# A change to a kernel

A Trainium2 kernel in raw Bass. Each change is traced through the code before it is run; then its result is given, and at the end why.

## The inputs

From the reference program:

~~~python
D_MODEL = 1024
BATCH = 1
SEQ = 512
DEPTH = 1
CHUNK = 64
S5_WIDTH = 512
S5_GROUP = 16
S5_GROUPS = S5_WIDTH // S5_GROUP
S5_STATE = 64
DT_MIN = 1e-3
DT_MAX = 1e-1
MLA_HEADS = 8
QK_NOPE = 64
QK_ROPE = 32
V_HEAD = 64
Q_LORA = 384
KV_LORA = 256
ROPE_THETA = 10000.0
Q_BLOCK = 128
SGU_WIDTH = 512
SGU_GROUPS = 4
SGU_CHUNK = 128
N_BRANCH = 3
BRANCH_WIDTH = 512
FF_HIDDEN = -(-8 * D_MODEL // (3 * 256)) * 256
DEEPNORM_ALPHA = (2 * DEPTH) ** 0.25
DEEPNORM_BETA = (8 * DEPTH) ** -0.25
LN_EPS = 1e-5
RMS_EPS = 1e-6
NEG_INF = -1e30
IN_WIDTHS = (S5_WIDTH, Q_LORA, KV_LORA, QK_ROPE, SGU_WIDTH, SGU_WIDTH, N_BRANCH * D_MODEL)
IN_OFFSETS = tuple(int(o) for o in np.cumsum(IN_WIDTHS)[:-1])
IN_WIDTH = sum(IN_WIDTHS)
_first_inputs = first_inputs
_narrow_inputs = first_inputs
DEPTH_2 = 2
N_MIXERS = 2
N_ATTN_LAYERS = (DEPTH_2 + 1) // 2
N_MLSTM_LAYERS = DEPTH_2 // 2
DIL_CONFIGS = ((128, 1), (512, 4), (2048, 16))
N_GROUPS = len(DIL_CONFIGS)
ATTN_HEADS = 8
def setup_inputs(seed=0):
    out = dict(first_inputs(seed))
    for name, value in second_inputs(seed + 1).items():
        if name != "x":
            out[name + "_2"] = value
    return out
def setup_inputs(seed=0):
    import zlib
    import numpy as np
    out = dict(_drawn_inputs(seed))
    spreads = {}
    factors = {'s5_b_glu': 8.0,
     'attn_norm_2': 8.0,
     'attn_w_in_2': 8.0,
     'attn_w_out_2': 8.0,
     'mlstm_norm_2': 64.0,
     'mlstm_w_in_2': 64.0,
     'mlstm_conv_w_2': 200.0,
     'mlstm_conv_b_2': 200.0,
     'mlstm_ig_bias_2': 200.0,
     'mlstm_fg_bias_2': 200.0,
     'mlstm_head_gain_2': 200.0,
     'mlstm_w_out_2': 64.0,
     'ffn_norm_2': 8.0,
     'ffn_w_in_2': 8.0,
     'ffn_w_out_2': 8.0}
    for name, (base, spread) in spreads.items():
        noise = np.random.default_rng([zlib.crc32(name.encode()), seed]).standard_normal(out[name].shape)
        drawn = base * np.exp(spread * noise) if base else spread * noise
        out[name] = jnp.asarray(drawn.astype(out[name].dtype))
    for name, factor in factors.items():
        out[name] = (out[name] * factor).astype(out[name].dtype)
    return out
~~~

## The kernel

This version passes the check below. Parts that the changes do not touch are left out, as marked.

~~~python
from contextlib import ExitStack
import numpy as np
import concourse.bass as bass
from concourse import mybir
F32 = mybir.dt.float32
F32R = mybir.dt.float32r
I32 = mybir.dt.int32
ALU = mybir.AluOpType
ACT = mybir.ActivationFunctionType
AX = mybir.AxisListType
P = 128
SEQ = 512
TB = SEQ // P
D = 1024
KD = D // P
FF = 2816
FFH = FF // P // 2
UNIT = 12 * P
N_RAW, N_SPLIT = 4, 2
ADA_COLS = 256
ALPHA = 2.0 ** 0.25
LN_EPS, RMS_EPS = 1e-5, 1e-6
NEG = -1e30
MLA_SCALE = float(96) ** -0.5
ATT_SCALE = float(128) ** -0.5
MAGIC = 1.5 * 2.0 ** 23
QUARTER = 1.5707962
TWO_PI = 6.283185
RUNS = [("w_proj", 8, 18), ("w_mla_v", 8, 1), ("w_mla_head", 5, 8), ("w_merge_a", 12, 16), ("w_glu", 8, 2),
# ... lines 30 to 36 left out
FIRST = {}
_u = 0
for _name, _size, _count in RUNS:
    FIRST[_name] = _u
    _u += _count
COLS = {}
# ... lines 43 to 49 left out
N_COLS = _c
SWAP16 = [(i + 16) % 32 for i in range(32)]
RES = {"mix": 0, "ff0": 1, "att": 3, "ff1": 4, "ml": 6, "ff2": 7}
SQ = {"ln0": 0, "ln1": 1, "att": 2, "ff1": 3, "ml": 4, "ff2": 5, "final": 6}
H_SPLIT = {"mix": 8, "ff0": 16, "att": 24, "ff1": 32, "ml": 40, "head": 48, "ff2": 56}
ML_AT = [0, 512, 896, 1152]
CONSTS = 2
ARENA = 99 * 1024
EXP_MAX = 88.0
PI_IN = 3.1415925
TURN = (6.28125, 1.9340515e-3, 1.2556552e-6)
def arena_base(nc, name="arena"):
    return nc.sbuf_base - ARENA
def pick(a, i):
    if isinstance(i, int):
        return a[:, i, :]
    return a[:, bass.ds(i, 1), :].rearrange("p a b -> p (a b)")
def col(a, i):
    return a[:, i:i + 1] if isinstance(i, int) else a[:, bass.ds(i, 1)]
def two_blocks(nc, t, out):
    ctx = ExitStack()
    with ctx:
        def sb(name, shape, dt=F32):
            return ctx.enter_context(nc.sbuf_tensor(name, shape, dt))
        def bank(name, n=1):
            return ctx.enter_context(nc.psum_tensor(name, [P, n * 512], F32))
        class Sems(dict):
            def __missing__(self, name):
                self[name] = ctx.enter_context(nc.semaphore(name))
                return self[name]
        S = Sems()
# ... lines 81 to 90 left out
        eps_rms = sb("eps_rms", [P, 1])
        ident = sb("ident", [P, P])
        ones = sb("ones", [P, P])
        rstd = sb("rstd", [P, SEQ])
        ln_cols = sb("ln_cols", [P, 4, 8])
        colv = sb("colv", [P, TB])
        ta = sb("ta", [P, SEQ])
        tb = sb("tb", [P, SEQ])
        sq = [sb(f"sq{i}", [P, SEQ]) for i in range(2)]
# ... lines 100 to 102 left out
        arena = ctx.enter_context(nc.sbuf_tensor("arena", [P, ARENA // 4], F32))
        arena_at = arena_base(nc)
        def at(kb, name, shape, dt=F32):
            n = 4 * int(np.prod(shape[1:]))
            assert kb * 1024 + n <= ARENA, name
            return nc.alloc_sbuf_tensor_at(name, shape, dt, offset=arena_at + int(kb * 1024))
        y_sgu = [at(8 * i, f"y_sgu{i}", [P, 4, SEQ], F32R) for i in range(2)]
        y_mla = [at(16 + 8 * i, f"y_mla{i}", [P, 4, SEQ], F32R) for i in range(2)]
        y_s5 = [at(32 + 8 * i, f"y_s5{i}", [P, 4, SEQ], F32R) for i in range(2)]
        proj = at(48, "proj", [P, 14, SEQ])
        vnat = at(76, "vnat", [P, TB, 512])
        ada_raw = [at((0, 8, 48, 56)[i], f"ada_raw{i}", [P, 8, ADA_COLS]) for i in range(4)]
        ada_sum = at(16, "ada_sum", [P, 48 * P])
        c_in = at(40, "c_in", [P, 8])
        c_act = at(41, "c_act", [P, 8])
        cqn = [at(32 + 6 * i, f"cqn{i}", [P, 3, SEQ], F32R) for i in range(2)]
        ckvn = [at(76 + 4 * i, f"ckvn{i}", [P, 2, SEQ], F32R) for i in range(2)]
        v_mla = at(68, "v_mla", [P, TB, 512])
        q_t = [at(44, "q_t", [P, SEQ]), sq[0]]
        k_t = [at(46, "k_t", [P, SEQ]), at(58, "k_t1", [P, SEQ])]
        cs_mla = at(84, "cs_mla", [P, SEQ])
        mla_mask = at(86, "mla_mask", [P, SEQ])
        rot_sum = at(88, "rot_sum", [P, P])
        v_h = rstd[:].rearrange("p (b n) -> p b n", b=TB)
        m_p = [at(89.5 + 2 * i, f"m_p{i}", [P, SEQ]) for i in range(2)]
        m_pt = [at(93.5 + 2 * i, f"m_pt{i}", [P, SEQ]) for i in range(2)]
        m_st = at(97.5, "m_st", [P, 3, 8])
        sgu_rows = at(84, "sgu_rows", [P, 4, 512])
        sgu_w = at(92, "sgu_w", [P, 4, P])
        bst = at(94, "bst", [P, TB, 6])
        mv = at(94.25, "mv", [P, TB, 2])
        sgu_r = at(94.5, "sgu_r", [P, TB])
        s5_b = at(48, "s5_b", [P, 2, 4, P])
        s5_c = at(52, "s5_c", [P, 2, 16, 32])
        s5_in = at(56, "s5_in", [P, 3, 16])
        s5_k = at(56.25, "s5_k", [P, 20, 16])
        s5_bs = at(32, "s5_bs", [P, 2, P])
        s5_cs = at(33, "s5_cs", [P, 2, 4, 32])
        s5_us = at(34, "s5_us", [P, SEQ])
# ... lines 142 to 146 left out
        s5_gi = [at(72 + 2 * i, f"s5_gi{i}", [P, SEQ]) for i in range(2)]
        s5_hr = at(58, "s5_hr", [P, SEQ])
        s5_hi = at(96, "s5_hi", [P, SEQ])
        s5_half = at(94, "s5_half", [P, SEQ])
        tidx = ta
        z = [at(48 + 20 * i, f"z{i}", [P, 4, SEQ], F32R) for i in range(2)]
        merged = [at(48 + 16 * i, f"merged{i}", [P, KD, SEQ], F32R) for i in range(2)]
        sig = [at(76 + 2 * i, f"sig{i}", [P, SEQ]) for i in range(2)]
        partial = at(80, "partial", [P, KD, SEQ])
        u_hi = at(0, "u_hi", [P, FFH, SEQ], F32R)
        u_lo = at(22, "u_lo", [P, FFH, SEQ], F32R)
        ff_s = at(44, "ff_s", [P, SEQ])
# ... lines 159 to 198 left out
        ba, bb, bc, bd = bab[:, 0:512], bab[:, 512:1024], bcd[:, 0:512], bcd[:, 512:1024]
        be = bank("be")
        bf = bank("bf")
        nat = [ba, bb, bc, bd]
        def by_residue(a):
            return a.rearrange("p (r l) -> p l r", r=4)
        block = ctx.enter_context(nc.Block())
        def wait(eng, name, value):
            if isinstance(value, int):
                if value > 0:
                    eng.wait_ge(S[name], value)
            else:
                eng.wait_ge(S[name], value)
                if eng is not nc.tensor and eng is not nc.sync:
                    eng.nop(nofuse=True)
        def peeled(eng, n, body):
            body(0)
            if n > 1:
                with eng.Fori(1, n) as i:
                    body(i)
# ... lines 219 to 339 left out
        def _(pe):
            def cols_mm(dst, slot, kb, xs, k0=0, used=True, split_after=None, between=None):
# ... lines 342 to 350 left out
                if used:
                    mm.then_inc(S["units_used"], 1)
                return mm
            def rows_mm(slot, ks, width, xs, first, last, used=True):
                for j, k in enumerate(ks):
                    blk = slice(j * width, (j + 1) * width)
                    for b in range(TB):
                        tok = slice(b * P, (b + 1) * P)
                        dst = nat[b][:, 0:width]
                        pe.matmul(dst, xs[0][:, k, tok], w_hi[slot][:, blk], start=first and j == 0, stop=False)
                        pe.matmul(dst, xs[1][:, k, tok], w_hi[slot][:, blk], start=False, stop=False)
                        mm = pe.matmul(dst, xs[0][:, k, tok], w_lo[slot][:, blk], start=False,
                                       stop=last and j == len(ks) - 1)
                mm.then_inc(S["units_used"], 1)
            def ready(u):
                pe.wait_ge(S["units_split"], u + 1)
# ... lines 367 to 415 left out
            def proj_pair(i):
                for s in range(2):
                    ready(i * 2 + s)
                    wait(pe, "proj_out", i * 2 + (s - 1))
                    cols_mm(g[s], s, 8, (h_hi, h_lo), split_after=0 if isinstance(i, int) and s == 0 else None)
            peeled(pe, 7, proj_pair)
            for u in range(4):
                ready(14 + u)
                rows_mm(u % 2, (2 * u, 2 * u + 1), 512, (h_hi, h_lo), u == 0, u == 3)
            pe.wait_ge(S["ada_used"], 24)
            pe.wait_ge(S["ada_1"], 1)
            for n in range(16, 48):
                mm = pe.matmul(be[:, n:n + 1], ada_sum[:, n * P:(n + 1) * P], ones[:, 0:1], start=True, stop=True)
            mm.then_inc(S["ada_mm"], 1)
            pe.wait_ge(S["vnat_done"], 1)
            pe.wait_ge(S["sgu_wmask"], 1)
            pe.wait_ge(S["vnat_read"], 1)
            for q in range(4):
                for n in range(TB):
                    mm = pe.matmul(nat[q][:, n * P:(n + 1) * P], vnat[:, n, q * P:(q + 1) * P], sgu_w[:, q, :],
                                   start=True, stop=True)
                mm.then_inc(S["sgu_mm"], 1)
            for n, (dst, src) in enumerate(((bf, ta), (be, tb))):
                pe.wait_ge(S["mla_sq"], n + 1)
                if n == 1:
                    pe.wait_ge(S["ada_2"], 1)
                pe.matmul(dst[:], ones[:], src[:], start=True, stop=True).then_inc(S["mla_sum"], 1)
            pe.wait_ge(S["kpe_cs"], 1)
            pe.wait_ge(S["proj_out"], 14)
            pe.matmul(g[0], rot_sum[:], m_p[0][:], start=True, stop=True).then_inc(S["kpe_mm"], 1)
            ready(18)
            pe.wait_ge(S["ckv_split"], 1)
            pe.wait_ge(S["sgu_out"], 4)
            rows_mm(0, (0, 1), 512, ckvn, True, True)
            pe.wait_ge(S["cq_split"], 1)
            pe.wait_ge(S["kpe_read"], 1)
            pe.wait_ge(S["v_mla_out"], 1)
            def mla_in(h, p):
                ready(h + FIRST["w_mla_head"])
                wait(pe, "mla_q_out", h)
                wait(pe, "mla_k_out", h)
                slot = (FIRST["w_mla_head"] + p) % 2
                cols_mm(g[0], slot, 3, cqn, 0, used=False)
                cols_mm(g[1], slot, 2, ckvn, 3)
# ... lines 460 to 719 left out
        def _(act):
# ... lines 721 to 729 left out
            def const(dst, name):
                act.dma_start(dst, t[name]).then_inc(S["consts"], 16)
            act.dma_start(c_in[:], t["c"]).then_inc(S["c_landed"], 16)
            for dst, name in ((cols[:], "cols"), (ident[:], "ident")):
                const(dst, name)
            act.dma_start(sgu_rows[:], t["sgu_rows"].partition_broadcast(P)).then_inc(S["sgu_consts"], 16)
            act.dma_start(sgu_w[:], t["sgu_w"]).then_inc(S["sgu_consts"], 16)
            wait(act, "c_landed", 16)
            act.activation(c_act[:], c_in[:], ACT.Silu).then_inc(S["c_act"], 1)
            high_parts(0)
            def proj_pair(i):
                for s in range(2):
                    wait(act, "units_used", i * 2 + (s + 1))
                    act.activation(pick(proj, i * 2 + s), g[s], ACT.Identity,
                                   bias=col(cols, i * 2 + (COLS["b_proj"] + s))).then_inc(S["proj_out"], 1)
            peeled(act, 7, proj_pair)
            wait(act, "vnat_read", 1)
            act.activation(vnat[:].rearrange("p a b -> p (a b)"), vnat[:].rearrange("p a b -> p (a b)"),
                           ACT.Gelu_apprx_tanh).then_inc(S["vnat_gelu"], 1)
            act.drain()
            act.activation(proj[:, 10:14, :].rearrange("p a b -> p (a b)"), proj[:, 10:14, :].rearrange("p a b -> p (a b)"),
                           ACT.Gelu_apprx_tanh).then_inc(S["usgu_gelu"], 1)
            wait(act, "fills", 1)
            wait(act, "sgu_stats", 1)
            act.activation(sgu_r[:], mv[:, :, 1], ACT.Sqrt, bias=eps_ln[:]).then_inc(S["sgu_std"], 1)
            wait(act, "sgu_out", 4)
            for dst, name in ((cs_mla, "cs_mla"), (mla_mask, "mla_mask"), (rot_sum, "rot_sum")):
                act.dma_start(dst[:], t[name]).then_inc(S["mla_consts"], 16)
            for n, (src, width) in enumerate(((bf, 384), (be, 256))):
                wait(act, "mla_sum", n + 1)
                act.activation(sq[n][:], src[:], ACT.Sqrt, scale=1.0 / width, bias=eps_rms[:]).then_inc(S["mla_std"], 1)
            wait(act, "cq_split", 1)
            wait(act, "ckv_split", 1)
            for dst, name in ((s5_in, "s5_in"), (s5_c, "s5_c"), (s5_b, "s5_b"), (tidx, "tidx")):
                act.dma_start(dst[:], t[name]).then_inc(S["s5_consts"], 16)
            wait(act, "kpe_mm", 1)
            for k in k_t:
                act.activation(k[64:128, :], g[0][64:128, :], ACT.Copy)
            act.drain().then_inc(S["kpe_read"], 1)
            wait(act, "s5_consts", 64)
            act.activation(s5_k[:, 0, :], s5_in[:, 2, :], ACT.Exp).then_inc(S["s5_dt"], 1)
            wait(act, "s5_lrdt", 1)
            act.activation(s5_k[:, 3, :], s5_k[:, 1, :], ACT.Exp).then_inc(S["s5_mag"], 1)
            wait(act, "s5_phase", 1)
            act.activation(s5_k[:, 8, :], s5_k[:, 7, :], ACT.Sin, scale=TWO_PI)
            act.activation(s5_k[:, 9, :], s5_k[:, 7, :], ACT.Sin, scale=TWO_PI / 2)
            act.drain().then_inc(S["s5_trig"], 1)
            wait(act, "units_used", 19)
            for b in range(TB):
                act.activation(v_mla[:, b, :], nat[b], ACT.Copy)
            act.drain().then_inc(S["v_mla_out"], 1)
            def mla_pair(i):
                for p in range(2):
                    wait(act, "units_used", i * 2 + (FIRST["w_mla_head"] + p + 1))
                    wait(act, "mla_scores", i * 8)
                    act.activation(k_t[p][0:64, :], g[1][0:64, :], ACT.Copy).then_inc(S["mla_k_out"], 1)
                if isinstance(i, int):
                    wait(act, "s5_folded", 1)
                wait(act, "mla_values", i * 8)
                act.activation(v_h, v_mla[:, :, slice(0, P) if isinstance(i, int) else bass.ds(i * P, P)], ACT.Copy)\
                   .then_inc(S["mla_v_out"], 1)
                def expo(b, p):
                    e, n = i * 8 + (2 * b + p), (b + 1) * P
                    wait(act, "mla_scored", e + 1)
                    act.activation(m_p[p][:, 0:n], m_p[p][:, 0:n], ACT.Exp, scale=-1.0, bias=m_st[:, 0, 2 * b + p:2 * b + p + 1],
                                   accum_out=m_st[:, 1, 2 * b + p:2 * b + p + 1]).then_inc(S["mla_exp"], 1)
                def copy(b, p):
                    e, n = i * 8 + (2 * b + p), (b + 1) * P
                    wait(act, "mla_turned", e + 1)
                    wait(act, "mla_values", e - 1)
                    act.activation(m_pt[p][:, 0:n], [bc, bd][p][:, 0:n], ACT.Copy).then_inc(S["mla_pt"], 1)
                expo(0, 0)
                expo(0, 1)
                for b in range(4):
                    for p in range(2):
                        copy(b, p)
                        if b < 3:
                            expo(b + 1, p)
            peeled(act, 4, mla_pair)
            wait(act, "mla_o", 4)
            wait(act, "s5_folded", 1)
            u0 = FIRST["w_merge_a"]
            def k_col(r, n):
# ... lines 813 to 956 left out
            def expo(a, r):
                wait(act, "att_scored", a * 4 + (r + 1))
                act.activation(a_p[r % 2][:], a_p[r % 2][:], ACT.Exp, scale=-1.0, bias=a_st[:, r:r + 1],
                               accum_out=a_st[:, 4 + r:5 + r]).then_inc(S["att_exp"], 1)
# ... lines 961 to 1069 left out
        def _(v):
            def split(hi, lo, src):
                v.tensor_copy(hi, src)
                v.drain()
                v.tensor_tensor(lo, src, hi, ALU.subtract)
            def c1(name, k=0):
                return cols[:, COLS[name] + k:COLS[name] + k + 1]
# ... lines 1077 to 1081 left out
            wait(v, "c_act", 1)
            def ada_chunk(n, s, landed):
                wait(v, f"ada_landed{s}", landed)
                dst = ada_sum[:, n * ADA_COLS:(n + 1) * ADA_COLS] if isinstance(n, int) else ada_sum[:, bass.ds(n * ADA_COLS, ADA_COLS)]
                v.tensor_scalar(dst, ada_raw[s][:, 0, :], c_act[:, 0:1], None, ALU.mult)
                for k in range(1, 8):
                    v.drain()
                    last = v.scalar_tensor_tensor(dst, ada_raw[s][:, k, :], c_act[:, k:k + 1], dst, ALU.mult, ALU.add)
                last.then_inc(S["ada_used"], 1)
# ... lines 1091 to 1095 left out
            v.tensor_scalar(ada[:, 8:16], ada[:, 8:16], 1.0, None, ALU.add).then_inc(S["ada_1"], 1)
# ... lines 1097 to 1111 left out
            def modulated(shift, scale, after):
                split_input(lambda k, dst: v.tensor_scalar(dst, x[:, k, :], ada[:, scale + k:scale + k + 1],
                                                           ada[:, shift + k:shift + k + 1], ALU.mult, ALU.add), after)
            modulated(0, 8, 0)
            with v.Fori(4, 12) as i:
                for s in range(2):
                    ada_chunk(i * 2 + s, s, i * 16 - 16)
            wait(v, "sgu_consts", 32)
            wait(v, "units_used", 18)
            for b in range(TB):
                v.tensor_tensor(vnat[:, b, :], nat[b], sgu_rows[:, 0, :], ALU.add)
            v.drain().then_inc(S["vnat_read"], 1)
            v.memset(sgu_w[64:128, :, 0:64], 0.0)
            v.drain().then_inc(S["sgu_wmask"], 1)
            wait(v, "ada_mm", 2)
            v.tensor_tensor(ada[:, 16:48], be[:, 16:48], cols[:, COLS["b_ada"] + 16:COLS["b_ada"] + 48], ALU.add)
            v.drain()
            v.tensor_scalar(ada[:, 16:24], ada[:, 16:24], 1.0, None, ALU.add)
# ... lines 1130 to 1216 left out
            def scale_x():
                for k in range(KD):
                    v.tensor_scalar(x[:, k, :], x[:, k, :], ALPHA, None, ALU.mult)
                v.drain()
            scale_x()
            wait(v, "usgu_gelu", 1)
            for q in range(4):
                wait(v, "sgu_mm", q + 1)
                v.tensor_tensor(ta[:].rearrange("p (n i) -> p n i", n=TB), nat[q].rearrange("p (n i) -> p n i", n=TB),
                                sgu_rows[:, 3, q * P:(q + 1) * P].unsqueeze(1).to_broadcast([P, TB, P]), ALU.add)
                v.drain()
                v.tensor_tensor(tb[:], ta[:], proj[:, 10 + q, :], ALU.mult)
                v.drain()
                split(y_sgu[0][:, q, :], y_sgu[1][:, q, :], tb[:])
                v.drain().then_inc(S["sgu_out"], 1)
            for n, (k0, k1, dst) in enumerate(((0, 3, ta), (3, 5, tb))):
                v.tensor_tensor(dst[:], proj[:, k0, :], proj[:, k0, :], ALU.mult)
                v.drain()
                for k in range(k0 + 1, k1):
                    v.tensor_tensor(rstd[:], proj[:, k, :], proj[:, k, :], ALU.mult)
                    v.drain()
                    v.tensor_tensor(dst[:], dst[:], rstd[:], ALU.add)
                    v.drain()
                v.drain().then_inc(S["mla_sq"], 1)
            wait(v, "mla_consts", 48)
            v.tensor_tensor(m_p[0][:], proj[:, 5, :], cs_mla[:], ALU.mult)
            v.drain().then_inc(S["kpe_cs"], 1)
            for n, (k0, k1, dst, name) in enumerate(((0, 3, cqn, "q_norm"), (3, 5, ckvn, "kv_norm"))):
                wait(v, "mla_std", n + 1)
                v.reciprocal(sq[n][:], sq[n][:])
                v.drain()
                for k in range(k0, k1):
                    v.scalar_tensor_tensor(rstd[:], proj[:, k, :], c1(name, k - k0), sq[n][:], ALU.mult, ALU.mult)
                    v.drain()
                    split(dst[0][:, k - k0, :], dst[1][:, k - k0, :], rstd[:])
                    v.drain()
                v.drain().then_inc(S[("cq_split", "ckv_split")[n]], 1)
            K = lambda r: s5_k[:, r, :]
            def ts(dst, a, s1, s2, op0, op1=None):
                v.tensor_scalar(dst, a, s1, s2, op0, op1) if op1 else v.tensor_scalar(dst, a, s1, None, op0)
                v.drain()
            def tt(dst, a, c, op):
                v.tensor_tensor(dst, a, c, op)
                v.drain()
# ... lines 1261 to 1263 left out
                for n, part in enumerate(TURN):
                    v.scalar_tensor_tensor(dst, k, -part, a if n == 0 else dst, ALU.mult, ALU.add)
                    v.drain()
            wait(v, "s5_dt", 1)
            tt(K(1), s5_in[:, 0, :], K(0), ALU.mult)
            v.drain().then_inc(S["s5_lrdt"], 1)
            tt(K(2), s5_in[:, 1, :], K(0), ALU.mult)
# ... lines 1271 to 1274 left out
            ts(K(11), K(7), -1.25 * 2.0 ** -15, 768.0, ALU.add, ALU.add)
            ts(K(11), K(11), -768.0, None, ALU.add)
            tt(K(12), K(7), K(11), ALU.subtract)
            wait(v, "s5_trig", 1)
            wait(v, "s5_mag", 1)
            tt(K(10), K(9), K(9), ALU.mult)
            ts(K(10), K(10), -2.0, 1.0, ALU.mult, ALU.add)
# ... lines 1282 to 1306 left out
            tt(cr, cr, w3(tb), ALU.subtract)
            ts(ci, w3(rstd), -1.0, None, ALU.mult)
            v.drain().then_inc(S["s5_folded"], 1)
            def mla_pair(i):
                for p in range(2):
                    wait(v, "units_used", i * 2 + (FIRST["w_mla_head"] + p + 1))
                    wait(v, "mla_scores", i * 8)
                    v.tensor_tensor(q_t[p][:], g[0], cs_mla[:], ALU.mult).then_inc(S["mla_q_out"], 1)
                def score(b, p):
                    e, n = i * 8 + (2 * b + p), (b + 1) * P
                    wait(v, "mla_scores", e + 1)
                    wait(v, "mla_turned", e - 1)
                    v.tensor_tensor_reduce(m_p[p][:, 0:n], [ba, bb][p][:, 0:n], mla_mask[:, SEQ - n:SEQ],
                                           -MLA_SCALE, 3e38, ALU.add, ALU.min, m_st[:, 0, 2 * b + p:2 * b + p + 1])\
                     .then_inc(S["mla_scored"], 1)
                def norm(b, p):
                    e, n = i * 8 + (2 * b + p), (b + 1) * P
                    wait(v, "mla_exp", e + 1)
                    r = m_st[:, 2, 2 * b + p:2 * b + p + 1]
                    v.reciprocal(r, m_st[:, 1, 2 * b + p:2 * b + p + 1])
                    v.drain()
                    v.tensor_scalar(m_p[p][:, 0:n], m_p[p][:, 0:n], r, None, ALU.mult).then_inc(S["mla_norm"], 1)
                for b in range(4):
                    score(b, 0)
                    score(b, 1)
                    norm(b, 0)
                    norm(b, 1)
                wait(v, "mla_values", i * 8 + 8)
                hi, lo = (pick(y, i) for y in y_mla)
                v.tensor_copy(hi, be[:])
                v.drain()
                v.tensor_tensor(lo, be[:], hi, ALU.subtract)
                v.drain().then_inc(S["mla_o"], 1)
            peeled(v, 4, mla_pair)
            def s5_tile(n, j):
                c_r, c_i, r, i = rstd[:], tb[:], s5_gr[j % 2][:], s5_gi[j % 2][:]
                cs, sn = s5_cos[j % 2][:], s5_sin[j % 2][:]
# ... lines 1344 to 1369 left out
            def gated(n, j, tile):
                wait(v, "gate_sig", n + 1)
                if j % 2 == 0:
                    v.tensor_tensor(tile, sig[0][:], be[:], ALU.mult).then_inc(S["gate_mul"], 1)
                else:
                    v.drain()
                    v.tensor_tensor(rstd[:], sig[1][:], bf[:], ALU.mult).then_inc(S["gate_mul"], 1)
                    v.drain()
                    v.tensor_tensor(tile, tile, rstd[:], ALU.add)
                    v.drain()
            def s5_y(c):
                wait(v, "s5_y", c * 4 + 4)
                u = pick(proj, c + 6)
                v.scalar_tensor_tensor(u, u, col(cols, c + COLS["s5_d"]), bc, ALU.mult, ALU.add)\
                 .then_inc(S["s5_y_read"], 1)
            def s5_chunk(it):
                for j in range(4):
                    n = it * 4 + j
                    s5_tile(n, j)
                    if not (isinstance(n, int) and n == 0):
                        gated(n - 1, (j - 1) % 4, pick(partial, it * 2 + (-1, 0, 0, 1)[j]))
                        if j == 0:
                            s5_y(it - 1)
            peeled(v, 4, s5_chunk)
            s5_y(3)
            gated(15, 3, partial[:, 7, :])
            for n in range(4):
                wait(v, "s5_gelu", n + 1)
                split(z[0][:, n, :], z[1][:, n, :], proj[:, 6 + n, :])
# ... lines 1399 to 1405 left out
            def merge_two(i):
                for s in range(2):
                    k = i * 2 + s
                    wait(v, "gate_sig", i * 2 + (17 + s))
                    v.tensor_tensor(ta[:], sq[s][:], nat[s], ALU.mult).then_inc(S["gate_mul"], 1)
                    v.drain()
                    tt(ta[:], ta[:], pick(partial, k), ALU.add)
                    split(pick(merged[0], k), pick(merged[1], k), ta[:])
                    v.drain().then_inc(S["merged"], 1)
            peeled(v, 4, merge_two)
# ... lines 1416 to 1460 left out
            def score(a, r):
                wait(v, "att_scores", a * 4 + (r + 1))
                wait(v, "att_turned", a * 4 + (r - 1))
                v.tensor_tensor_reduce(a_p[r % 2][:], bab[:, 0:768], att_mask[:, r, :], -ATT_SCALE, 3e38, ALU.add,
                                       ALU.min, a_st[:, r:r + 1]).then_inc(S["att_scored"], 1)
            def norm(a, r):
                wait(v, "att_exp", a * 4 + (r + 1))
                v.reciprocal(a_st[:, 8 + r:9 + r], a_st[:, 4 + r:5 + r])
                v.drain()
                v.tensor_scalar(a_p[r % 2][:], a_p[r % 2][:], a_st[:, 8 + r:9 + r], None, ALU.mult)\
                 .then_inc(S["att_norm"], 1)
# ... lines 1472 to 1598 left out
def _cols(v):
    return v.reshape(-1, P).T
# ... lines 1601 to 1648 left out
    def put(name, a):
        c[:, COLS[name]:COLS[name] + a.shape[1]] = a
# ... lines 1651 to 1715 left out
def kernel(**inputs):
# ... lines 1717 to 1720 left out
    t = {k[3:]: nc.dram_tensor(k, a.shape, mybir.dt.from_np(a.dtype), kind="ExternalInput").ap() for k, a in arrays.items()}
    out = nc.dram_tensor("out_x", (P, KD, SEQ), F32, kind="ExternalOutput").ap()
# ... lines 1723 to 1727 left out
~~~

## The check

Each version is built for the chip and then run in the instruction-level simulator with its race detector on. The run must end, and the outputs must be finite and agree with the reference within bounds. A version can fail by a data race, a semaphore race, a deadlock, NaN or inf, wrong values, a read of memory that it has not written, or a refusal by the build. The simulator fills memory that was never written with NaN and refuses most reads of bytes that still belong to an earlier tile.

## Change 1, to the kernel above

~~~diff
--- before.py
+++ after.py
@@ -92,6 +92,9 @@
         ident = sb("ident", [P, P])
         ones = sb("ones", [P, P])
         rstd = sb("rstd", [P, SEQ])
+        c_in = sb("c_in", [P, 8])
+        c_act = sb("c_act", [P, 8])
+        m_st = sb("m_st", [P, 3, 8])
         ln_cols = sb("ln_cols", [P, 4, 8])
         colv = sb("colv", [P, TB])
         ta = sb("ta", [P, SEQ])
@@ -110,32 +113,29 @@
         y_mla = [at(16 + 8 * i, f"y_mla{i}", [P, 4, SEQ], F32R) for i in range(2)]
         y_s5 = [at(32 + 8 * i, f"y_s5{i}", [P, 4, SEQ], F32R) for i in range(2)]
         proj = at(48, "proj", [P, 14, SEQ])
-        vnat = at(76, "vnat", [P, TB, 512])
+        vnat = at(0, "vnat", [P, TB, 512])
         ada_raw = [at((0, 8, 48, 56)[i], f"ada_raw{i}", [P, 8, ADA_COLS]) for i in range(4)]
-        ada_sum = at(16, "ada_sum", [P, 48 * P])
-        c_in = at(40, "c_in", [P, 8])
-        c_act = at(41, "c_act", [P, 8])
+        ada_sum = at(16, "ada_sum", [P, 32 * P])
         cqn = [at(32 + 6 * i, f"cqn{i}", [P, 3, SEQ], F32R) for i in range(2)]
         ckvn = [at(76 + 4 * i, f"ckvn{i}", [P, 2, SEQ], F32R) for i in range(2)]
         v_mla = at(68, "v_mla", [P, TB, 512])
         q_t = [at(44, "q_t", [P, SEQ]), sq[0]]
         k_t = [at(46, "k_t", [P, SEQ]), at(58, "k_t1", [P, SEQ])]
-        cs_mla = at(84, "cs_mla", [P, SEQ])
-        mla_mask = at(86, "mla_mask", [P, SEQ])
-        rot_sum = at(88, "rot_sum", [P, P])
+        cs_mla = at(50, "cs_mla", [P, SEQ])
+        mla_mask = at(48, "mla_mask", [P, SEQ])
+        rot_sum = at(52, "rot_sum", [P, P])
         v_h = rstd[:].rearrange("p (b n) -> p b n", b=TB)
-        m_p = [at(89.5 + 2 * i, f"m_p{i}", [P, SEQ]) for i in range(2)]
-        m_pt = [at(93.5 + 2 * i, f"m_pt{i}", [P, SEQ]) for i in range(2)]
-        m_st = at(97.5, "m_st", [P, 3, 8])
+        m_p = [at(52.5 + 2 * i, f"m_p{i}", [P, SEQ]) for i in range(2)]
+        m_pt = [at(95 + 2 * i, f"m_pt{i}", [P, SEQ]) for i in range(2)]
         sgu_rows = at(84, "sgu_rows", [P, 4, 512])
         sgu_w = at(92, "sgu_w", [P, 4, P])
         bst = at(94, "bst", [P, TB, 6])
         mv = at(94.25, "mv", [P, TB, 2])
         sgu_r = at(94.5, "sgu_r", [P, TB])
-        s5_b = at(48, "s5_b", [P, 2, 4, P])
-        s5_c = at(52, "s5_c", [P, 2, 16, 32])
-        s5_in = at(56, "s5_in", [P, 3, 16])
-        s5_k = at(56.25, "s5_k", [P, 20, 16])
+        s5_b = at(84, "s5_b", [P, 2, 4, P])
+        s5_c = at(88, "s5_c", [P, 2, 16, 32])
+        s5_in = at(56.5, "s5_in", [P, 3, 16])
+        s5_k = at(56.75, "s5_k", [P, 20, 16])
         s5_bs = at(32, "s5_bs", [P, 2, P])
         s5_cs = at(33, "s5_cs", [P, 2, 4, 32])
         s5_us = at(34, "s5_us", [P, SEQ])
@@ -147,12 +147,12 @@
         s5_gi = [at(72 + 2 * i, f"s5_gi{i}", [P, SEQ]) for i in range(2)]
         s5_hr = at(58, "s5_hr", [P, SEQ])
         s5_hi = at(96, "s5_hi", [P, SEQ])
-        s5_half = at(94, "s5_half", [P, SEQ])
+        s5_half = at(82, "s5_half", [P, SEQ])
         tidx = ta
-        z = [at(48 + 20 * i, f"z{i}", [P, 4, SEQ], F32R) for i in range(2)]
-        merged = [at(48 + 16 * i, f"merged{i}", [P, KD, SEQ], F32R) for i in range(2)]
-        sig = [at(76 + 2 * i, f"sig{i}", [P, SEQ]) for i in range(2)]
-        partial = at(80, "partial", [P, KD, SEQ])
+        z = [at((84, 68)[i], f"z{i}", [P, 4, SEQ], F32R) for i in range(2)]
+        merged = [at(16 * i, f"merged{i}", [P, KD, SEQ], F32R) for i in range(2)]
+        sig = [at(92 + 2 * i, f"sig{i}", [P, SEQ]) for i in range(2)]
+        partial = [at((48, 76)[i], f"partial{i}", [P, 4, SEQ]) for i in range(2)]
         u_hi = at(0, "u_hi", [P, FFH, SEQ], F32R)
         u_lo = at(22, "u_lo", [P, FFH, SEQ], F32R)
         ff_s = at(44, "ff_s", [P, SEQ])
@@ -199,6 +199,7 @@
         ba, bb, bc, bd = bab[:, 0:512], bab[:, 512:1024], bcd[:, 0:512], bcd[:, 512:1024]
         be = bank("be")
         bf = bank("bf")
+        v_banks = [g[0], g[1], be[:], bf[:]]
         nat = [ba, bb, bc, bd]
         def by_residue(a):
             return a.rearrange("p (r l) -> p l r", r=4)
@@ -351,7 +352,7 @@
                 if used:
                     mm.then_inc(S["units_used"], 1)
                 return mm
-            def rows_mm(slot, ks, width, xs, first, last, used=True):
+            def rows_mm(slot, ks, width, xs, first, last, nat=nat):
                 for j, k in enumerate(ks):
                     blk = slice(j * width, (j + 1) * width)
                     for b in range(TB):
@@ -419,14 +420,22 @@
                     wait(pe, "proj_out", i * 2 + (s - 1))
                     cols_mm(g[s], s, 8, (h_hi, h_lo), split_after=0 if isinstance(i, int) and s == 0 else None)
             peeled(pe, 7, proj_pair)
+            for n, (dst, src) in enumerate(((bf, ta), (be, tb))):
+                pe.wait_ge(S["mla_sq"], n + 1)
+                if n == 1:
+                    pe.wait_ge(S["ada_1"], 1)
+                pe.matmul(dst[:], ones[:], src[:], start=True, stop=True).then_inc(S["mla_sum"], 1)
             for u in range(4):
                 ready(14 + u)
                 rows_mm(u % 2, (2 * u, 2 * u + 1), 512, (h_hi, h_lo), u == 0, u == 3)
             pe.wait_ge(S["ada_used"], 24)
             pe.wait_ge(S["ada_1"], 1)
+            pe.wait_ge(S["mla_std"], 2)
             for n in range(16, 48):
-                mm = pe.matmul(be[:, n:n + 1], ada_sum[:, n * P:(n + 1) * P], ones[:, 0:1], start=True, stop=True)
+                mm = pe.matmul(be[:, n:n + 1], ada_sum[:, (n - 16) * P:(n - 15) * P], ones[:, 0:1], start=True, stop=True)
             mm.then_inc(S["ada_mm"], 1)
+            pe.wait_ge(S["kpe_cs"], 1)
+            pe.matmul(g[0], rot_sum[:], m_p[0][:], start=True, stop=True).then_inc(S["kpe_mm"], 1)
             pe.wait_ge(S["vnat_done"], 1)
             pe.wait_ge(S["sgu_wmask"], 1)
             pe.wait_ge(S["vnat_read"], 1)
@@ -435,21 +444,14 @@
                     mm = pe.matmul(nat[q][:, n * P:(n + 1) * P], vnat[:, n, q * P:(q + 1) * P], sgu_w[:, q, :],
                                    start=True, stop=True)
                 mm.then_inc(S["sgu_mm"], 1)
-            for n, (dst, src) in enumerate(((bf, ta), (be, tb))):
-                pe.wait_ge(S["mla_sq"], n + 1)
-                if n == 1:
-                    pe.wait_ge(S["ada_2"], 1)
-                pe.matmul(dst[:], ones[:], src[:], start=True, stop=True).then_inc(S["mla_sum"], 1)
-            pe.wait_ge(S["kpe_cs"], 1)
-            pe.wait_ge(S["proj_out"], 14)
-            pe.matmul(g[0], rot_sum[:], m_p[0][:], start=True, stop=True).then_inc(S["kpe_mm"], 1)
             ready(18)
             pe.wait_ge(S["ckv_split"], 1)
+            pe.wait_ge(S["kpe_read"], 1)
+            pe.wait_ge(S["ada_2"], 1)
+            rows_mm(0, (0, 1), 512, ckvn, True, True, nat=v_banks)
+            pe.wait_ge(S["cq_split"], 1)
+            pe.wait_ge(S["v_mla_out"], 1)
             pe.wait_ge(S["sgu_out"], 4)
-            rows_mm(0, (0, 1), 512, ckvn, True, True)
-            pe.wait_ge(S["cq_split"], 1)
-            pe.wait_ge(S["kpe_read"], 1)
-            pe.wait_ge(S["v_mla_out"], 1)
             def mla_in(h, p):
                 ready(h + FIRST["w_mla_head"])
                 wait(pe, "mla_q_out", h)
@@ -732,61 +734,60 @@
             act.dma_start(c_in[:], t["c"]).then_inc(S["c_landed"], 16)
             for dst, name in ((cols[:], "cols"), (ident[:], "ident")):
                 const(dst, name)
-            act.dma_start(sgu_rows[:], t["sgu_rows"].partition_broadcast(P)).then_inc(S["sgu_consts"], 16)
-            act.dma_start(sgu_w[:], t["sgu_w"]).then_inc(S["sgu_consts"], 16)
             wait(act, "c_landed", 16)
             act.activation(c_act[:], c_in[:], ACT.Silu).then_inc(S["c_act"], 1)
             high_parts(0)
+            act.dma_start(sgu_rows[:], t["sgu_rows"].partition_broadcast(P)).then_inc(S["sgu_consts"], 16)
+            act.dma_start(sgu_w[:], t["sgu_w"]).then_inc(S["sgu_consts"], 16)
             def proj_pair(i):
                 for s in range(2):
                     wait(act, "units_used", i * 2 + (s + 1))
                     act.activation(pick(proj, i * 2 + s), g[s], ACT.Identity,
                                    bias=col(cols, i * 2 + (COLS["b_proj"] + s))).then_inc(S["proj_out"], 1)
             peeled(act, 7, proj_pair)
+            wait(act, "fills", 1)
+            for n, (src, width) in enumerate(((bf, 384), (be, 256))):
+                wait(act, "mla_sum", n + 1)
+                act.activation(sq[n][:], src[:], ACT.Sqrt, scale=1.0 / width, bias=eps_rms[:]).then_inc(S["mla_std"], 1)
+            act.activation(proj[:, 10:14, :].rearrange("p a b -> p (a b)"), proj[:, 10:14, :].rearrange("p a b -> p (a b)"),
+                           ACT.Gelu_apprx_tanh).then_inc(S["usgu_gelu"], 1)
+            wait(act, "cq_split", 1)
+            wait(act, "ckv_split", 1)
+            for dst, name in ((cs_mla, "cs_mla"), (rot_sum, "rot_sum"), (mla_mask, "mla_mask")):
+                act.dma_start(dst[:], t[name]).then_inc(S["mla_consts"], 16)
+            act.dma_start(s5_in[:], t["s5_in"]).then_inc(S["s5_consts"], 16)
             wait(act, "vnat_read", 1)
             act.activation(vnat[:].rearrange("p a b -> p (a b)"), vnat[:].rearrange("p a b -> p (a b)"),
                            ACT.Gelu_apprx_tanh).then_inc(S["vnat_gelu"], 1)
-            act.drain()
-            act.activation(proj[:, 10:14, :].rearrange("p a b -> p (a b)"), proj[:, 10:14, :].rearrange("p a b -> p (a b)"),
-                           ACT.Gelu_apprx_tanh).then_inc(S["usgu_gelu"], 1)
-            wait(act, "fills", 1)
             wait(act, "sgu_stats", 1)
             act.activation(sgu_r[:], mv[:, :, 1], ACT.Sqrt, bias=eps_ln[:]).then_inc(S["sgu_std"], 1)
-            wait(act, "sgu_out", 4)
-            for dst, name in ((cs_mla, "cs_mla"), (mla_mask, "mla_mask"), (rot_sum, "rot_sum")):
-                act.dma_start(dst[:], t[name]).then_inc(S["mla_consts"], 16)
-            for n, (src, width) in enumerate(((bf, 384), (be, 256))):
-                wait(act, "mla_sum", n + 1)
-                act.activation(sq[n][:], src[:], ACT.Sqrt, scale=1.0 / width, bias=eps_rms[:]).then_inc(S["mla_std"], 1)
-            wait(act, "cq_split", 1)
-            wait(act, "ckv_split", 1)
-            for dst, name in ((s5_in, "s5_in"), (s5_c, "s5_c"), (s5_b, "s5_b"), (tidx, "tidx")):
-                act.dma_start(dst[:], t[name]).then_inc(S["s5_consts"], 16)
             wait(act, "kpe_mm", 1)
             for k in k_t:
                 act.activation(k[64:128, :], g[0][64:128, :], ACT.Copy)
             act.drain().then_inc(S["kpe_read"], 1)
-            wait(act, "s5_consts", 64)
-            act.activation(s5_k[:, 0, :], s5_in[:, 2, :], ACT.Exp).then_inc(S["s5_dt"], 1)
-            wait(act, "s5_lrdt", 1)
-            act.activation(s5_k[:, 3, :], s5_k[:, 1, :], ACT.Exp).then_inc(S["s5_mag"], 1)
-            wait(act, "s5_phase", 1)
-            act.activation(s5_k[:, 8, :], s5_k[:, 7, :], ACT.Sin, scale=TWO_PI)
-            act.activation(s5_k[:, 9, :], s5_k[:, 7, :], ACT.Sin, scale=TWO_PI / 2)
-            act.drain().then_inc(S["s5_trig"], 1)
+            wait(act, "sgu_out", 4)
+            for dst, name in ((s5_c, "s5_c"), (s5_b, "s5_b"), (tidx, "tidx")):
+                act.dma_start(dst[:], t[name]).then_inc(S["s5_consts"], 16)
             wait(act, "units_used", 19)
             for b in range(TB):
-                act.activation(v_mla[:, b, :], nat[b], ACT.Copy)
+                act.activation(v_mla[:, b, :], v_banks[b], ACT.Copy)
             act.drain().then_inc(S["v_mla_out"], 1)
+            def s5_constants():
+                wait(act, "s5_consts", 64)
+                act.activation(s5_k[:, 0, :], s5_in[:, 2, :], ACT.Exp).then_inc(S["s5_dt"], 1)
+                wait(act, "s5_lrdt", 1)
+                act.activation(s5_k[:, 3, :], s5_k[:, 1, :], ACT.Exp).then_inc(S["s5_mag"], 1)
+                wait(act, "s5_phase", 1)
+                act.activation(s5_k[:, 8, :], s5_k[:, 7, :], ACT.Sin, scale=TWO_PI)
+                act.activation(s5_k[:, 9, :], s5_k[:, 7, :], ACT.Sin, scale=TWO_PI / 2)
+                act.drain().then_inc(S["s5_trig"], 1)
             def mla_pair(i):
                 for p in range(2):
                     wait(act, "units_used", i * 2 + (FIRST["w_mla_head"] + p + 1))
                     wait(act, "mla_scores", i * 8)
                     act.activation(k_t[p][0:64, :], g[1][0:64, :], ACT.Copy).then_inc(S["mla_k_out"], 1)
-                if isinstance(i, int):
-                    wait(act, "s5_folded", 1)
                 wait(act, "mla_values", i * 8)
-                act.activation(v_h, v_mla[:, :, slice(0, P) if isinstance(i, int) else bass.ds(i * P, P)], ACT.Copy)\
+                act.activation(v_h, v_mla[:, :, slice(i * P, i * P + P) if isinstance(i, int) else bass.ds(i * P, P)], ACT.Copy)\
                    .then_inc(S["mla_v_out"], 1)
                 def expo(b, p):
                     e, n = i * 8 + (2 * b + p), (b + 1) * P
@@ -805,7 +806,11 @@
                         copy(b, p)
                         if b < 3:
                             expo(b + 1, p)
-            peeled(act, 4, mla_pair)
+            mla_pair(0)
+            s5_constants()
+            with act.Fori(1, 3) as i:
+                mla_pair(i)
+            mla_pair(3)
             wait(act, "mla_o", 4)
             wait(act, "s5_folded", 1)
             u0 = FIRST["w_merge_a"]
@@ -1082,7 +1087,7 @@
             wait(v, "c_act", 1)
             def ada_chunk(n, s, landed):
                 wait(v, f"ada_landed{s}", landed)
-                dst = ada_sum[:, n * ADA_COLS:(n + 1) * ADA_COLS] if isinstance(n, int) else ada_sum[:, bass.ds(n * ADA_COLS, ADA_COLS)]
+                dst = ada_sum[:, n * ADA_COLS:(n + 1) * ADA_COLS] if isinstance(n, int) else ada_sum[:, bass.ds((n - 8) * ADA_COLS, ADA_COLS)]
                 v.tensor_scalar(dst, ada_raw[s][:, 0, :], c_act[:, 0:1], None, ALU.mult)
                 for k in range(1, 8):
                     v.drain()
@@ -1113,9 +1118,32 @@
                 split_input(lambda k, dst: v.tensor_scalar(dst, x[:, k, :], ada[:, scale + k:scale + k + 1],
                                                            ada[:, shift + k:shift + k + 1], ALU.mult, ALU.add), after)
             modulated(0, 8, 0)
-            with v.Fori(4, 12) as i:
-                for s in range(2):
-                    ada_chunk(i * 2 + s, s, i * 16 - 16)
+            def ada_chunks(first, last):
+                with v.Fori(first, last) as i:
+                    for s in range(2):
+                        ada_chunk(i * 2 + s, s, i * 16 - 16)
+            ada_chunks(4, 8)
+            wait(v, "proj_out", 5)
+            for k0, k1, dst in ((0, 3, ta), (3, 5, tb)):
+                v.tensor_tensor(dst[:], proj[:, k0, :], proj[:, k0, :], ALU.mult)
+                v.drain()
+                for k in range(k0 + 1, k1):
+                    v.tensor_tensor(rstd[:], proj[:, k, :], proj[:, k, :], ALU.mult)
+                    v.drain()
+                    v.tensor_tensor(dst[:], dst[:], rstd[:], ALU.add)
+                    v.drain()
+                v.drain().then_inc(S["mla_sq"], 1)
+            ada_chunks(8, 12)
+            for n, (k0, k1, dst, name) in enumerate(((0, 3, cqn, "q_norm"), (3, 5, ckvn, "kv_norm"))):
+                wait(v, "mla_std", n + 1)
+                v.reciprocal(sq[n][:], sq[n][:])
+                v.drain()
+                for k in range(k0, k1):
+                    v.scalar_tensor_tensor(rstd[:], proj[:, k, :], c1(name, k - k0), sq[n][:], ALU.mult, ALU.mult)
+                    v.drain()
+                    split(dst[0][:, k - k0, :], dst[1][:, k - k0, :], rstd[:])
+                    v.drain()
+                v.drain().then_inc(S[("cq_split", "ckv_split")[n]], 1)
             wait(v, "sgu_consts", 32)
             wait(v, "units_used", 18)
             for b in range(TB):
@@ -1123,6 +1151,10 @@
             v.drain().then_inc(S["vnat_read"], 1)
             v.memset(sgu_w[64:128, :, 0:64], 0.0)
             v.drain().then_inc(S["sgu_wmask"], 1)
+            wait(v, "mla_consts", 48)
+            wait(v, "proj_out", 6)
+            v.tensor_tensor(m_p[0][:], proj[:, 5, :], cs_mla[:], ALU.mult)
+            v.drain().then_inc(S["kpe_cs"], 1)
             wait(v, "ada_mm", 2)
             v.tensor_tensor(ada[:, 16:48], be[:, 16:48], cols[:, COLS["b_ada"] + 16:COLS["b_ada"] + 48], ALU.add)
             v.drain()
@@ -1221,7 +1253,7 @@
             scale_x()
             wait(v, "usgu_gelu", 1)
             for q in range(4):
-                wait(v, "sgu_mm", q + 1)
+                wait(v, "sgu_mm", 4)
                 v.tensor_tensor(ta[:].rearrange("p (n i) -> p n i", n=TB), nat[q].rearrange("p (n i) -> p n i", n=TB),
                                 sgu_rows[:, 3, q * P:(q + 1) * P].unsqueeze(1).to_broadcast([P, TB, P]), ALU.add)
                 v.drain()
@@ -1229,28 +1261,6 @@
                 v.drain()
                 split(y_sgu[0][:, q, :], y_sgu[1][:, q, :], tb[:])
                 v.drain().then_inc(S["sgu_out"], 1)
-            for n, (k0, k1, dst) in enumerate(((0, 3, ta), (3, 5, tb))):
-                v.tensor_tensor(dst[:], proj[:, k0, :], proj[:, k0, :], ALU.mult)
-                v.drain()
-                for k in range(k0 + 1, k1):
-                    v.tensor_tensor(rstd[:], proj[:, k, :], proj[:, k, :], ALU.mult)
-                    v.drain()
-                    v.tensor_tensor(dst[:], dst[:], rstd[:], ALU.add)
-                    v.drain()
-                v.drain().then_inc(S["mla_sq"], 1)
-            wait(v, "mla_consts", 48)
-            v.tensor_tensor(m_p[0][:], proj[:, 5, :], cs_mla[:], ALU.mult)
-            v.drain().then_inc(S["kpe_cs"], 1)
-            for n, (k0, k1, dst, name) in enumerate(((0, 3, cqn, "q_norm"), (3, 5, ckvn, "kv_norm"))):
-                wait(v, "mla_std", n + 1)
-                v.reciprocal(sq[n][:], sq[n][:])
-                v.drain()
-                for k in range(k0, k1):
-                    v.scalar_tensor_tensor(rstd[:], proj[:, k, :], c1(name, k - k0), sq[n][:], ALU.mult, ALU.mult)
-                    v.drain()
-                    split(dst[0][:, k - k0, :], dst[1][:, k - k0, :], rstd[:])
-                    v.drain()
-                v.drain().then_inc(S[("cq_split", "ckv_split")[n]], 1)
             K = lambda r: s5_k[:, r, :]
             def ts(dst, a, s1, s2, op0, op1=None):
                 v.tensor_scalar(dst, a, s1, s2, op0, op1) if op1 else v.tensor_scalar(dst, a, s1, None, op0)
@@ -1264,6 +1274,37 @@
                 for n, part in enumerate(TURN):
                     v.scalar_tensor_tensor(dst, k, -part, a if n == 0 else dst, ALU.mult, ALU.add)
                     v.drain()
+            def mla_pair(i):
+                for p in range(2):
+                    wait(v, "units_used", i * 2 + (FIRST["w_mla_head"] + p + 1))
+                    wait(v, "mla_scores", i * 8)
+                    v.tensor_tensor(q_t[p][:], g[0], cs_mla[:], ALU.mult).then_inc(S["mla_q_out"], 1)
+                def score(b, p):
+                    e, n = i * 8 + (2 * b + p), (b + 1) * P
+                    wait(v, "mla_scores", e + 1)
+                    wait(v, "mla_turned", e - 1)
+                    v.tensor_tensor_reduce(m_p[p][:, 0:n], [ba, bb][p][:, 0:n], mla_mask[:, SEQ - n:SEQ],
+                                           -MLA_SCALE, 3e38, ALU.add, ALU.min, m_st[:, 0, 2 * b + p:2 * b + p + 1])\
+                     .then_inc(S["mla_scored"], 1)
+                def norm(b, p):
+                    e, n = i * 8 + (2 * b + p), (b + 1) * P
+                    wait(v, "mla_exp", e + 1)
+                    r = m_st[:, 2, 2 * b + p:2 * b + p + 1]
+                    v.reciprocal(r, m_st[:, 1, 2 * b + p:2 * b + p + 1])
+                    v.drain()
+                    v.tensor_scalar(m_p[p][:, 0:n], m_p[p][:, 0:n], r, None, ALU.mult).then_inc(S["mla_norm"], 1)
+                for b in range(4):
+                    score(b, 0)
+                    score(b, 1)
+                    norm(b, 0)
+                    norm(b, 1)
+                wait(v, "mla_values", i * 8 + 8)
+                hi, lo = (pick(y, i) for y in y_mla)
+                v.tensor_copy(hi, be[:])
+                v.drain()
+                v.tensor_tensor(lo, be[:], hi, ALU.subtract)
+                v.drain().then_inc(S["mla_o"], 1)
+            mla_pair(0)
             wait(v, "s5_dt", 1)
             tt(K(1), s5_in[:, 0, :], K(0), ALU.mult)
             v.drain().then_inc(S["s5_lrdt"], 1)
@@ -1275,6 +1316,8 @@
             ts(K(11), K(7), -1.25 * 2.0 ** -15, 768.0, ALU.add, ALU.add)
             ts(K(11), K(11), -768.0, None, ALU.add)
             tt(K(12), K(7), K(11), ALU.subtract)
+            with v.Fori(1, 3) as i:
+                mla_pair(i)
             wait(v, "s5_trig", 1)
             wait(v, "s5_mag", 1)
             tt(K(10), K(9), K(9), ALU.mult)
@@ -1307,37 +1350,7 @@
             tt(cr, cr, w3(tb), ALU.subtract)
             ts(ci, w3(rstd), -1.0, None, ALU.mult)
             v.drain().then_inc(S["s5_folded"], 1)
-            def mla_pair(i):
-                for p in range(2):
-                    wait(v, "units_used", i * 2 + (FIRST["w_mla_head"] + p + 1))
-                    wait(v, "mla_scores", i * 8)
-                    v.tensor_tensor(q_t[p][:], g[0], cs_mla[:], ALU.mult).then_inc(S["mla_q_out"], 1)
-                def score(b, p):
-                    e, n = i * 8 + (2 * b + p), (b + 1) * P
-                    wait(v, "mla_scores", e + 1)
-                    wait(v, "mla_turned", e - 1)
-                    v.tensor_tensor_reduce(m_p[p][:, 0:n], [ba, bb][p][:, 0:n], mla_mask[:, SEQ - n:SEQ],
-                                           -MLA_SCALE, 3e38, ALU.add, ALU.min, m_st[:, 0, 2 * b + p:2 * b + p + 1])\
-                     .then_inc(S["mla_scored"], 1)
-                def norm(b, p):
-                    e, n = i * 8 + (2 * b + p), (b + 1) * P
-                    wait(v, "mla_exp", e + 1)
-                    r = m_st[:, 2, 2 * b + p:2 * b + p + 1]
-                    v.reciprocal(r, m_st[:, 1, 2 * b + p:2 * b + p + 1])
-                    v.drain()
-                    v.tensor_scalar(m_p[p][:, 0:n], m_p[p][:, 0:n], r, None, ALU.mult).then_inc(S["mla_norm"], 1)
-                for b in range(4):
-                    score(b, 0)
-                    score(b, 1)
-                    norm(b, 0)
-                    norm(b, 1)
-                wait(v, "mla_values", i * 8 + 8)
-                hi, lo = (pick(y, i) for y in y_mla)
-                v.tensor_copy(hi, be[:])
-                v.drain()
-                v.tensor_tensor(lo, be[:], hi, ALU.subtract)
-                v.drain().then_inc(S["mla_o"], 1)
-            peeled(v, 4, mla_pair)
+            mla_pair(3)
             def s5_tile(n, j):
                 c_r, c_i, r, i = rstd[:], tb[:], s5_gr[j % 2][:], s5_gi[j % 2][:]
                 cs, sn = s5_cos[j % 2][:], s5_sin[j % 2][:]
@@ -1387,12 +1400,12 @@
                     n = it * 4 + j
                     s5_tile(n, j)
                     if not (isinstance(n, int) and n == 0):
-                        gated(n - 1, (j - 1) % 4, pick(partial, it * 2 + (-1, 0, 0, 1)[j]))
+                        gated(n - 1, (j - 1) % 4, pick(partial[(1, 0, 0, 1)[j]], it - 1 if j == 0 else it))
                         if j == 0:
                             s5_y(it - 1)
             peeled(v, 4, s5_chunk)
             s5_y(3)
-            gated(15, 3, partial[:, 7, :])
+            gated(15, 3, partial[1][:, 3, :])
             for n in range(4):
                 wait(v, "s5_gelu", n + 1)
                 split(z[0][:, n, :], z[1][:, n, :], proj[:, 6 + n, :])
@@ -1409,7 +1422,7 @@
                     wait(v, "gate_sig", i * 2 + (17 + s))
                     v.tensor_tensor(ta[:], sq[s][:], nat[s], ALU.mult).then_inc(S["gate_mul"], 1)
                     v.drain()
-                    tt(ta[:], ta[:], pick(partial, k), ALU.add)
+                    tt(ta[:], ta[:], pick(partial[s], i), ALU.add)
                     split(pick(merged[0], k), pick(merged[1], k), ta[:])
                     v.drain().then_inc(S["merged"], 1)
             peeled(v, 4, merge_two)
~~~

### Trace

1. Hunks, in the diff's order.
   - `c_in`, `c_act`, `m_st` leave the arena.
   - `vnat` moves 76→0 KiB. `ada_sum` shrinks to 16..32. `cs_mla`, `mla_mask`, `rot_sum`, `m_p`, `s5_in`, `s5_k` go into 48..58; `m_pt` to 95; `s5_b`/`s5_c` to 84/88; `s5_half` to 82; `z`, `merged`, `sig` move; `partial` is split in two.
   - `v_banks` = g[0], g[1], be, bf.
   - PE: the `mla_sum` and `kpe` matmuls move earlier; waits on `mla_std`, `kpe_read`, `ada_2`, `sgu_out` move; the wait on `proj_out` 14 goes.
   - ACT: Sqrt pair and `usgu_gelu` move ahead of the vnat Gelu, and an `act.drain()` is deleted; DMAs move; S5 constants follow pair 0; its `s5_folded` wait goes from `mla_pair`.
   - Vector: ada chunks split in two, norms move earlier, `sgu_mm` wait becomes 4, S5 constants are interleaved with pairs, `partial` is reindexed.

2. Arena, early phase. `vnat` at 0..8 KiB covers `ada_raw0`. The vector engine writes it after `ada_chunks(8, 12)`, whose last reads precede and have drained norm code after them. `y_sgu[0]` also covers 0..8; its first write follows `wait(v, "sgu_mm", 4)`, when PE has read all of `vnat`. Closed.

3. `ada_sum`: 32·128·4 = 16384 B, so 16..32. Chunk 8 writes column (8−8)·256 = 0, chunk 23 ends at 4096. PE reads (n−16)·128: n=16 gives 0, n=47 ends at 4096. The first eight chunks fill columns 0..2047; their caller is left out. Chunk 8 overwrites what the first ada matmuls read; the printed `ada_1` increment sits earlier on the vector queue, with its feeding wait left out.

4. Is 48..58 free when loaded? `proj` rows 0..4 occupy 48..58. ACT waits `cq_split` and `ckv_split` before the DMAs, so the vector reads are over. `mla_mask` 48..50, `cs_mla` 50..52, `rot_sum` 52..52.5, `m_p` 52.5..56.5, `s5_in` 56.5, `s5_k` 56.75 plus 1280 B ends at 58.0. `k_t1` at 58..60 is `proj` row 5, read before `kpe_cs`; ACT writes after `kpe_mm`. `m_pt[1]` ends at exactly 99 KiB, the assert's limit. `s5_b`/`s5_c` replace `sgu_rows` after `sgu_out` 4.

5. `v_mla` at 68..76 covers `proj` rows 10..13, and PE no longer waits `sgu_out` before the value matmuls. ACT itself has `wait(act, "sgu_out", 4)` before the copies. Closed by that line.

6. PSUM. be gets ada columns 0..15, then the norm sum (after `ada_1`), then columns 16..47 (after `mla_std` 2), then values (after `ada_2`). bf is read by the first Sqrt, covered by `mla_std`. g[1] is rewritten after `kpe_read`, carried by an ACT drain. g[0] in the kpe matmul no longer has `proj_out` 14; `kpe_cs` follows `cq_split` and DMAs issued on ACT's queue, and PE has waited `mla_std` 2, produced after the row-12 read of g[0] on ACT's strict FIFO. Weaker than before, but probably ordered.

7. Could ACT's `v_h` (a view of `rstd`) collide with the fold, now that `s5_folded` is not awaited? The fold sits between vector pairs 2 and 3. In pair 3 ACT waits `units_used` for h=7; PE's `mla_in(7)` waits `mla_q_out` 7, issued by the vector engine only after the fold's drain. So `v_h` is written after the fold. In the other direction, the vector engine leaves pair 2 only at `mla_values` 24. For pair 0, `mla_in(1)` needs `mla_q_out` 1, after the norms' `rstd` use. Closed.

8. Constants handshake: ACT finishes pair 0, sends `s5_dt`, the vector engine sends `s5_lrdt`, ACT `s5_mag`, then phase (left out) and `s5_trig`. Both engines then run 1, 2 and 3. No cycle appears. The pauses around `ada_chunks` depend on `proj_out` 5 and then `mla_std`; the loading queue's order is left out.

9. The deleted drain. Before: the projections, the vnat Gelu, `act.drain()`, then Gelu over `proj[:, 10:14, :]`. Now:
   `peeled(act, 7, proj_pair)` writes `proj` rows 0..13. Then come `wait(act, "fills", 1)`, `wait(act, "mla_sum", 1)`, a Sqrt, `wait(act, "mla_sum", 2)`, a Sqrt, and Gelu over `proj[:, 10:14, :]`.
   Does any wait imply that rows 12 and 13 have landed? They are signalled by `proj_out` 13 and 14. Trip 0: PE's second matmul waits `proj_out` 0, so nothing. Trip 3, s=1: it waits 6. Last trip, i=6, s=1: `wait(pe, "proj_out", 6*2+0)` = 12, covering rows 0..11.

10. Following `mla_sum` back: PE waits `mla_sq` n+1 and, for n=1, `ada_1`. The vector engine raises `mla_sq` after `wait(v, "proj_out", 5)`. The strongest fact reaching ACT is therefore `proj_out` 12, through PE's program order. Rows 10 and 11 are covered; rows 12 and 13 are not. `fills` carries constants by its name; its producer is left out, and it was awaited after this Gelu in the old code.

11. Is ACT's own order enough? The Trainium skill states strict FIFO queueing for ScalarE, but its Vector page warns that a same-engine read after write needs a semaphore, and gives a ScalarE accumulator case that reads stale. It also says one intervening op removed the measured staleness on VectorE, so two Sqrts may hide it in time, yet supply no ordering edge. Around it, this kernel drains or awaits each same-engine dependency, e.g. `act.drain().then_inc(S["v_mla_out"], 1)` before ACT reads `v_mla`. So the write of `proj` rows 12 and 13 and their Gelu read and in-place rewrite have no drain or covering wait.

12. Remaining. `partial`: old index it·2−1 becomes `partial[1][it-1]`, it·2 `partial[0][it]`, it·2+1 `partial[1][it]`; the merge reads `partial[s][i]`. These agree. Row 3 of `partial[1]` (82..84) covers `s5_half`, but its first write comes after `s5_tile(15, 3)` in the vector order. `s5_half` replaces `ckvn` lo after the heads. `z`, `merged` and `sig` follow the S5 tiles; their PE readers are partly left out. `pick(y, 3)` and `slice(i * P, i * P + P)` serve the integer third pair.

13. Weighing: addresses, PSUM handoffs and the `rstd` sharing close. The one unclosed access is ACT's Gelu over rows 12 and 13, met early and on every schedule as an unordered pair; the remaining doubt is whether the detector accepts ACT's in-order execution. The forecast is a data race on `proj`.

Verdict before the run: it fails with a data race (chance of passing: 36 in 100).

### Result

The version failed with a data race.

~~~text
RaceCondition: Single-core race (core 0)
READ(proj_55) without proper synchronization with prior op WRITE(proj_55) which is Activation instruction #27, but this READ is only synchronized with Activation instructions through #26.
Prior Instruction I-8554 : ACT Activation out=[dt.float32@proj_55_set:R[Activation_tmp_8552][[7168, 128], [1, 512]]] in=[dt.float32@gg_set:[[1024, 128], [1, 512]], dt.float32@cols_set:R[Activation_tmp_8546][[223, 128], [1, 1]], 1, 0] func=ActivationFunctionType.Identity  update:S[proj_out]++1
Current Instruction I-8579 : ACT Activation out=[dt.float32@proj_55_set+5120:[[7168, 128], [1, 2048]]] in=[dt.float32@proj_55_set+5120:[[7168, 128], [1, 2048]], 0, 1, 0] func=ActivationFunctionType.Gelu_apprx_tanh  update:S[usgu_gelu]++1
~~~

## Trying a fix

Steps 9 to 11 already found this fault. Offset 5120 in `READ(proj_55)` is row 10; the write reads `gg_set` at offset 0, `g[0]`, so with rows through 11 covered, #27 is row 12. A repair needs an ACT completion point, here directly after the projections.

~~~diff
--- before.py
+++ after.py
@@ -746,4 +746,5 @@
                                    bias=col(cols, i * 2 + (COLS["b_proj"] + s))).then_inc(S["proj_out"], 1)
             peeled(act, 7, proj_pair)
+            act.drain()
             wait(act, "fills", 1)
             for n, (src, width) in enumerate(((bf, 384), (be, 256))):
~~~

The drain completes all fourteen projection writes before either Sqrt and the Gelu, and the passing kernel relied on an ACT drain for the same edge. The `mla_std` increments follow the last `g` reads in either version, which covers the matmul that lost its `proj_out` wait. No count or address changes, and the drain waits on no other engine, so no cycle arises. The risk is a later race hidden by this one among the moved buffers or left-out lines. Chance of passing: 77 in 100.

The patched version passed the check.

The pass confirms that an ACT completion point between the projections and the Gelu cures the race; the patched version was not run on a chip. The race itself needed the drain only somewhere between the last projection and the Gelu. The chosen place, ahead of both Sqrts, is one such place. The change's moves all stay.

## Why change 1 failed

The deciding rule comes from the message: ACT's queue order alone does not synchronize a read with an earlier ACT write. In the passing kernel the `act.drain()` between the two Gelus protected these rows.

Chip harm is unclear: the Trainium skill warns that a same-engine read after write needs a semaphore, but one intervening op removed the staleness measured on VectorE, and two Sqrts intervene here.

The trace in hindsight. Steps 9 and 10 decided it, and step 11 rightly refused queue order as a closure.

Step 12 is false in "the integer third pair": the call is `mla_pair(3)`, the fourth of pairs 0 to 3. It is also false that `sig` follows the S5 tiles: `gated` reads `sig` between the tiles, inside `s5_chunk`. Step 1 lists PE's wait on `mla_std` among the waits that move, but the diff adds it; the printed PE code before had none.

The result settles step 13's doubt whether the detector accepts ACT's in-order execution: it does not. Step 6's doubt about `g[0]` is closed in both versions: the Sqrts that raise `mla_std` come after the `g[0]` read on ACT, and PE waits for `mla_std` 2 before the matmul. Steps 3, 8, 10 and 12 leaned in part on left-out lines: the wait feeding `ada_1`, the loading queue's order, the producer of `fills`, and PE's readers of `z`.

To carry over. When a reordering moves an instruction that reads its own engine's earlier output and drops the drain before it, look first for another drain that still stands between the write and the read. If there is none, work out the last instruction of that engine that the remaining waits carry back, and compare it with the write of the last row read.
